# A change to a kernel

A Trainium2 kernel in raw Bass. Each change is traced through the code before it is run; then its result is given, and at the end why.

## The inputs

From the reference program:

~~~python
D_MODEL = 1024
BATCH = 1
SEQ = 256
DEPTH = 4
DEC_BATCH = 8
DEC_SEQ = 1
PAST_LEN = 256
PAGE_SIZE = 128
N_MIXERS = 3
N_RET_LAYERS = (DEPTH + 2) // 3
N_POOL_LAYERS = (DEPTH + 1) // 3
N_ATT_LAYERS = DEPTH // 3
RET_HEADS = 4
RET_DK = D_MODEL // RET_HEADS
RET_DV = 2 * D_MODEL // RET_HEADS
RET_CHUNK = 128
RET_IN = 2 * RET_HEADS * RET_DK + 2 * RET_HEADS * RET_DV
POOL_WINDOWS = (2, 4, 8, 16)
POOL_GROUPS = len(POOL_WINDOWS)
POOL_GW = D_MODEL // POOL_GROUPS
POOL_PREV = max(POOL_WINDOWS) - 1
ATT_GROUPS = ((128, 1), (512, 4), (2048, 16))
ATT_HEADS = 16
ATT_DH = D_MODEL // ATT_HEADS
ATT_IN = len(ATT_GROUPS) * 3 * ATT_HEADS * ATT_DH
FFN_HIDDEN = ((8 * D_MODEL + 3 * 256 - 1) // (3 * 256)) * 256
NORM_EPS = 1e-6
GN_EPS = 1e-5
NEG_INF = -1e30
kernel_name = 'hybrid_retention_pool_dilated_decoder_step'
_drawn_inputs = setup_inputs
def setup_inputs(seed: int = 0) -> dict:
    key = jax.random.key(seed)
    ks = jax.random.split(key, 16)
    d = D_MODEL
    def nrm(k, shape, scale=1.0):
        return jax.random.normal(k, shape, jnp.float32) * scale
    wb = [min(w, PAST_LEN) for (w, _) in ATT_GROUPS]
    return {
        'x_prompt': nrm(ks[0], (BATCH, SEQ, d)),
        'x_sample': nrm(ks[1], (DEC_BATCH, DEC_SEQ, d)),
        'state_ret': nrm(ks[2], (N_RET_LAYERS, DEC_BATCH, RET_HEADS, RET_DK, RET_DV)),
        'state_pool': nrm(ks[3], (N_POOL_LAYERS, DEC_BATCH, POOL_PREV, d)),
        'cache_kv_g0': nrm(ks[4], (N_ATT_LAYERS, DEC_BATCH, wb[0], 2, ATT_HEADS, ATT_DH)),
        'cache_kv_g1': nrm(ks[5], (N_ATT_LAYERS, DEC_BATCH, wb[1], 2, ATT_HEADS, ATT_DH)),
        'cache_kv_g2': nrm(ks[6], (N_ATT_LAYERS, DEC_BATCH, wb[2], 2, ATT_HEADS, ATT_DH)),
        'norm_gains': 1.0 + nrm(ks[7], (DEPTH, 4, d), 0.05),
        'w_in_ret': nrm(ks[8], (N_RET_LAYERS, d, RET_IN), d ** -0.5),
        'w_out_ret': nrm(ks[9], (N_RET_LAYERS, RET_HEADS * RET_DV, d), (RET_HEADS * RET_DV) ** -0.5),
        'w_grp_pool': nrm(ks[10], (N_POOL_LAYERS, POOL_GROUPS, POOL_GW, POOL_GW), POOL_GW ** -0.5),
        'scale_pool': 1.0 + nrm(ks[11], (N_POOL_LAYERS, d), 0.1),
        'w_in_attn': nrm(ks[12], (N_ATT_LAYERS, d, ATT_IN), d ** -0.5),
        'w_out_attn': nrm(ks[13], (N_ATT_LAYERS, d, d), d ** -0.5),
        'w_ffn_in': nrm(ks[14], (DEPTH, d, 2 * FFN_HIDDEN), d ** -0.5),
        'w_ffn_out': nrm(ks[15], (DEPTH, FFN_HIDDEN, d), FFN_HIDDEN ** -0.5),
    }
def setup_inputs(seed=0):
    import zlib
    import numpy as np
    out = dict(_drawn_inputs(seed))
    spreads = {}
    factors = {}
    for name, (base, spread) in spreads.items():
        noise = np.random.default_rng([zlib.crc32(name.encode()), seed]).standard_normal(out[name].shape)
        drawn = base * np.exp(spread * noise) if base else spread * noise
        out[name] = __import__('jax').numpy.asarray(drawn.astype(out[name].dtype))
    for name, factor in factors.items():
        out[name] = (out[name] * factor).astype(out[name].dtype)
    return out
~~~

## The kernel

This version passes the check below. Parts that the changes do not touch are left out, as marked.

~~~python
from contextlib import ExitStack
import numpy as np
import concourse.bass as bass
from concourse import mybir
F32 = mybir.dt.float32
F32R = mybir.dt.float32r
ALU = mybir.AluOpType
ACT = mybir.ActivationFunctionType
AX = mybir.AxisListType
P = 128
D = 1024
SEQ = 256
DECB = 8
T = SEQ + DECB
KD = D // P
# ... lines 16 to 18 left out
RH, RDK, RDV = 4, 256, 512
AH, ADH = 16, 64
# ... lines 21 to 25 left out
UC = 256
# ... lines 27 to 34 left out
def shape_tables():
# ... lines 36 to 56 left out
    att = np.zeros((P, ATT_TAB), np.float32)
    at = 0
    for c in range(2):
        for g, (w, dil) in enumerate(GROUPS):
# ... lines 61 to 65 left out
            at += (c + 1) * P
    for h in range(AH):
        att[:, at + h] = -s[0, h] * (P - n)
    b_new = np.full((P, AH), -1e30)
# ... lines 70 to 80 stand in the diff
     y_prompt, y_sample, ret_p, ret_s, pool_p, pool_s, kv0_p, kv0_s, kv1_p, kv1_s, kv2_p, kv2_s) = io
    caches, kv_p, kv_s = (cache0, cache1, cache2), (kv0_p, kv1_p, kv2_p), (kv0_s, kv1_s, kv2_s)
# ... lines 83 to 85 left out
    where = {}
    for sub in range(N_SUB):
# ... lines 88 to 124 left out
    for sub in range(N_SUB):
        end = where[sub + 1, "in"] if sub + 1 < N_SUB else NU
        whole = sub % 2 == 0 and sub // 2 % 3 == 0
        after = sub % 2 == 1 and sub // 2 % 3 == 0
# ... lines 129 to 131 left out
    pair_at = {}
    npair = 0
    for sub in range(N_SUB):
# ... lines 135 to 148 left out
    with ctx:
        def sb(name, shape, dt=F32, stack=ctx):
            return stack.enter_context(nc.sbuf_tensor(name, shape, dt))
        def sem(name):
            return ctx.enter_context(nc.semaphore(name))
        acc = ctx.enter_context(nc.psum_tensor("acc", [P, 4, 512], F32))
        mix = ctx.enter_context(nc.psum_tensor("mix", [P, 4, 512], F32))
# ... lines 156 to 160 left out
        sq = sb("sq", [P, KD, T])
        g_hi = sb("g_hi", [P, KD, T], F32R)
        g_lo = sb("g_lo", [P, KD, T], F32R)
# ... lines 164 to 166 left out
        rstd_post = sb("rstd_post", [P, T])
        rstd_pre = sb("rstd_pre", [P, T])
        ident, ones = tbase[:, 0:P], tbase[:, P:2 * P]
# ... lines 170 to 205 left out
        with ExitStack() as s:
            tatt = sb("tatt", [P, ATT_TAB], F32, s)
            aq = sb("aq", [P, 2, 3, 2, T], F32, s)
# ... lines 209 to 225 stand in the diff
        DT = tret[:, 0:RH * P].rearrange("p (h n) -> p h n", h=RH)
        XI = tret[:, RH * P:2 * RH * P].rearrange("p (h n) -> p h n", h=RH)
# ... lines 228 to 230 left out
        gT = sq[:, :, :].rearrange("p (r v) t -> p r v t", r=2)
        gstd, k_row = std, rstd_post[0:DECB, 0:RDK]
# ... lines 233 to 239 stand in the diff
        hi_split, lo_by_dve, lo_by_pool = sem("hi_split"), sem("lo_by_dve"), sem("lo_by_pool")
        unit_done, acc_read = sem("unit_done"), sem("acc_read")
# ... lines 242 to 244 left out
        ao_hi_ready, ao_lo_ready = sem("ao_hi_ready"), sem("ao_lo_ready")
# ... lines 246 to 269 left out
        prev_turned, prevT_ready, xn_ready, xn_turned, pout_ready, pool_stored = (
            sem("prev_turned"), sem("prevT_ready"), sem("xn_ready"), sem("xn_turned"), sem("pout_ready"),
# ... lines 272 to 278 stand in the diff
        srow_stored = [sem(f"srow_stored{i}") for i in range(2)]
# ... lines 280 to 285 stand in the diff
                        sem("dpv_read"))
# ... lines 287 to 298 left out
        def _(act):
            A = nc.scalar.activation
            def hi(u):
                if u >= NU:
                    return
                act.wait_ge(raw_landed[u % RAW], 16 * (u // RAW + 1))
                if u >= SPL:
                    act.wait_ge(unit_done, u - SPL + 1)
                A(w_hi[:, u % SPL, 0:size[u]], raw[:, u % RAW, 0:size[u]], ACT.Copy).then_inc(hi_split, 1)
            def pre_norm(sub):
                kind = 0 if sub % 2 == 0 else 2
# ... lines 310 to 463 left out
            def pool_mixer(sub):
                u0 = where[sub, "out"]
# ... lines 466 to 476 left out
                act.dma_start(pool_s[0, :, PREV - 1, :], pout[0:DECB, 1, :]).then_inc(pool_stored, 16)
                for g in range(4):
                    act.wait_ge(z_ready, g + 1)
                    A(g_hi[:, 2 * g:2 * g + 2, :], zf[:, g % 2], ACT.Copy).then_inc(z_hi_ready, 1)
                for p in range(4):
                    hi(u0 + p + 2)
                    post_square(sub, p)
# ... lines 484 to 503 stand in the diff
                    par = quad % 2
                    act.wait_ge(row_turned, n + 1)
                    dst = avrow[:, par, g] if kv else akrow
                    if kv == 0 and krows[0]:
                        act.wait_ge(kv_stored, 16 * krows[0])
                    if quad >= 2 and n % 6 == 0:
                        act.wait_ge(row_stored[par], 16 * 3 * (quad // 2))
                    if quad and n % 6 == 0:
                        act.wait_ge(srow_stored[1 - par], 16 * 6 * ((quad + 1) // 2))
                        act.wait_ge(new_in[1 - par], 16 * 6 * ((quad + 1) // 2))
                    A(dst, mix[:, 2, :].rearrange("p (c k) -> p c k", c=2), ACT.Copy)
                    A(srow[:, g, kv, :], mix[0:DECB, 3, 0:UC], ACT.Copy).then_inc(row_evac, 1)
                    act.wait_ge(row_evac, n + 1)
                    cols = slice(quad * UC, (quad + 1) * UC)
                    out = kv_p[g][0, 0].rearrange("w t h e -> w t (h e)")[:, kv, cols]
                    if g == 0:
                        src = dst[:, 1, :]
                    else:
                        out, src = out.rearrange("(c p) n -> p c n", p=P), dst
                    act.dma_start(out, src).then_inc(row_stored[par] if kv else kv_stored, 16)
                    if kv == 0:
                        krows[0] += 1
                    sout = kv_s[g][0, :, 0].rearrange("b t h e -> b t (h e)")[:, kv, cols]
                    act.dma_start(sout, srow[:, g, kv, :]).then_inc(srow_stored[par], 16)
                def exps(i):
# ... lines 529 to 583 stand in the diff
                for par in range(2):
                    act.wait_ge(row_stored[par], 16 * 6)
                    act.wait_ge(srow_stored[par], 16 * 12)
# ... lines 587 to 597 left out
            for j in range(6):
                act.wait_ge(fin_turned, j + 1)
                half = slice((j % 2) * 512, (j % 2) * 512 + 512)
                if j < 4:
                    A(rows_out[:, j // 2, half], mix[:, j, :], ACT.Copy).then_inc(fin_ready, 1)
# ... lines 603 to 609 left out
        def _(dve):
            TT, TS, STT = nc.vector.tensor_tensor, nc.vector.tensor_scalar, nc.vector.scalar_tensor_tensor
# ... lines 612 to 616 left out
            def link(ins):
                dve.wait_ge(dve_step, mark(ins))
            def wide(ap, n):
                return ap.unsqueeze(1).broadcast_to([ap.shape[0], n, ap.shape[-1]])
            def lo(u):
                if u >= NU or on_pool[u]:
                    return
                dve.wait_ge(hi_split, u + 1)
                TT(w_lo[:, u % SPL, 0:size[u]], raw[:, u % RAW, 0:size[u]],
                   w_hi[:, u % SPL, 0:size[u]].bitcast(F32), ALU.subtract).then_inc(lo_by_dve, 1)
            def pair_bank(pair):
                return acc[:, 2 * (pair % 2):2 * (pair % 2) + 2, 0:T]
# ... lines 629 to 792 left out
            def pool_mixer(sub):
# ... lines 794 to 805 left out
                for g, w in enumerate(WINDOWS):
                    pair = xn[:, 2 * g:2 * g + 2, :]
                    link(nc.vector.tensor_copy(pad[:, 0, :, 16:], pair[:, :, 0:SEQ]))
                    for lev in range(g + 1):
                        sh, src, dst = 2 ** lev, pad[:, lev % 2], pad[:, 1 - lev % 2, :, 16:]
                        if lev == g:
                            dst = wsum[:, :, 0:SEQ]
# ... lines 813 to 819 left out
                    TT(zf[:, g % 2], wsum[:], pair, ALU.subtract).then_inc(z_ready, 1)
                for p in range(4):
# ... lines 822 to 828 stand in the diff
                    a = 64 * (hh % 2)
# ... lines 830 to 911 stand in the diff
            for sub in range(N_SUB):
# ... lines 913 to 923 left out
        def _(pool):
            TT = nc.gpsimd.tensor_tensor
            def lo(u):
                if u >= NU or not on_pool[u]:
                    return
                pool.wait_ge(hi_split, u + 1)
                TT(w_lo[:, u % SPL, 0:size[u]], raw[:, u % RAW, 0:size[u]],
                   w_hi[:, u % SPL, 0:size[u]].bitcast(F32), ALU.subtract).then_inc(lo_by_pool, 1)
            def ret_mixer(sub):
                r = ret_subs.index(sub)
                u0 = where[sub, "in"]
# ... lines 935 to 952 left out
            def ffn(sub):
                lay = sub // 2
                u0 = where[sub, "in"]
                for j in range(KF // 2):
                    lo(u0 + 2 * j + 2)
                    pool.wait_ge(h_hi_ready, (KF // 2) * lay + j + 1)
                    TT(h_lo[:, 2 * j:2 * j + 2, :], hid[:, j % 2], h_hi[:, 2 * j:2 * j + 2, :].bitcast(F32),
                       ALU.subtract).then_inc(h_lo_ready, 1)
# ... lines 961 to 964 left out
            for sub in range(N_SUB):
                if sub % 2:
                    ffn(sub)
                elif sub == POOL_SUB:
                    pool.wait_ge(unit_done, where[sub, "in"])
                    nc.gpsimd.memset(pad[:], 0.0).then_inc(pad_zeroed, 1)
                    for g in range(4):
                        pool.wait_ge(z_hi_ready, g + 1)
                        TT(g_lo[:, 2 * g:2 * g + 2, :], zf[:, g % 2], g_hi[:, 2 * g:2 * g + 2, :].bitcast(F32),
                           ALU.subtract).then_inc(z_lo_ready, 1)
                    for p in range(4):
                        lo(where[sub, "out"] + p + 2)
# ... lines 977 to 984 stand in the diff
                    for p in range(4):
                        lo(where[sub, "out"] + p + 2)
# ... lines 987 to 989 left out
        def _(pe):
            MM, TR = nc.tensor.matmul, nc.tensor.transpose
            def proj(u, pair, x_hi, x_lo, ks, first=True, last=True, ready=None, at=0,
                     done=True, between=()):
                between = dict(enumerate(between))
# ... lines 995 to 998 left out
                if first and pair >= 2:
                    pe.wait_ge(acc_read, pair - 1)
# ... lines 1001 to 1020 left out
            def g_ready(sub):
                def wait(k):
                    pe.wait_ge(g_lo_ready, gbase(sub) + k + 1)
                return wait
# ... lines 1025 to 1030 left out
            def pre_stat(sub):
                column_sums([(sq[:, 0, :], (pre_summed, sub + 1)), (sq[:, 1, :], None)], stat)
# ... lines 1033 to 1064 left out
                def query(n):
                    g, b = 32 * r + n, n % 8
                    pe.wait_ge(st_updated, g + 1)
                    for vt in range(4):
                        for kt in range(2):
                            ins = MM(mix[:, 0, vt * 8 + b:vt * 8 + b + 1],
                                     st_out[:, g % 2, kt, vt * P:(vt + 1) * P],
                                     rq[:, (n // 8) % 2, kt, SEQ + b:SEQ + b + 1], start=(kt == 0), stop=(kt == 1))
                    ins.then_inc(qs_done, 1)
# ... lines 1074 to 1177 left out
            def ffn(sub):
                lay = sub // 2
                u0, uo = where[sub, "in"], where[sub, "out"]
                p0, po = pair_at[sub, "in"], pair_at[sub, "out"]
# ... lines 1182 to 1190 left out
            def pool_mixer(sub):
# ... lines 1192 to 1200 left out
                for bank in range(4):
                    for k in range(4):
                        a, b = (SEQ - PREV, SEQ) if bank < 2 else (SEQ, T)
                        ins = TR(mix[0:b - a, bank, k * P:(k + 1) * P], xn[:, 4 * (bank % 2) + k, a:b], ident)
                    ins.then_inc(xn_turned, 1)
                for g in range(4):
                    pe.wait_ge(z_lo_ready, g + 1)
# ... lines 1208 to 1222 stand in the diff
                        ins = TR(mix[0:DECB, 3, t * P:(t + 1) * P], src[:, t, SEQ:T], ident)
                    ins.then_inc(row_turned, 1)
                    turned[0] += 1
                def values(i):
                    quad, hh, c = i // 8, i % 8 // 2, i % 2
                    pe.wait_ge(pt_ready, i + 1)
                    if i:
                        pe.wait_ge(pv_read, i)
                    pe.wait_ge(row_evac, 6 * (quad + 1))
                    t = hh // 2
                    blocks = [(g, kb) for g in range(3) for kb in range(c + 1)]
                    for n, (g, kb) in enumerate(blocks):
                        ins = MM(mix[:, 1, 2 * P:3 * P], avrow[:, quad % 2, g, kb, t * P:(t + 1) * P],
                                 pT[:, n * P:(n + 1) * P], start=(n == 0), stop=(n == len(blocks) - 1))
                    ins.then_inc(pv_done, 1)
                def turn_probs(i):
                    n = 3 * (i % 2 + 1)
                    pe.wait_ge(p_ready, i + 1)
                    if i:
                        pe.wait_ge(pt_ready, i)
# ... lines 1243 to 1327 stand in the diff
                elif sub == POOL_SUB:
                    pool_mixer(sub)
                elif sub == ATT_SUB:
# ... lines 1331 to 1364 left out
~~~

## The check

Each version is built for the chip and then run in the instruction-level simulator with its race detector on. The run must end, and the outputs must be finite and agree with the reference within bounds. A version can fail by a data race, a semaphore race, a deadlock, NaN or inf, wrong values, a read of memory that it has not written, or a refusal by the build. The simulator fills memory that was never written with NaN and refuses most reads of bytes that still belong to an earlier tile.

## Change 1, to the kernel above

~~~diff
--- before.py
+++ after.py
@@ -70,11 +70,16 @@
     for h in range(AH):
         b_new[0:64, h] = -s[1, h] * 4.0 * (64 - n[0:64])
         b_new[64:80, h] = -s[2, h] * 16.0 * (16 - n[0:16])
-        b_new[96:99, h] = 0.0
+        b_new[list(NEW_ROW), h] = 0.0
     att[:, at + AH:at + 2 * AH] = b_new
+    at += 2 * AH
+    for b in range(DECB):
+        for j, g in enumerate((1, 1, 1, 1, 2, 2, 0, 1)):
+            att[[DECB * g + b, 32 + DECB * g + b], at + 8 * b + j] = 1.0
     return base, ret, pool, att
 RET_TAB = 2 * RH * P + RH + DECB
-ATT_TAB = 3 * P + 6 * P + 2 * AH
+NEW_ROW = (96, 112, 80)
+ATT_TAB = 3 * P + 6 * P + 2 * AH + 8 * DECB
 def trunk(nc, io):
     (x_prompt, x_sample, state_ret, state_pool, cache0, cache1, cache2, gains_d, w_in_ret, w_out_ret,
      w_grp, scale_pool, w_in_attn, w_out_attn, w_ffn_in, w_ffn_out, t_base, t_ret, t_pool, t_att,
@@ -209,17 +214,13 @@
             ak = sb("ak", [P, 2, 3, 2, T], F32, s)
             avrow = sb("avrow", [P, 2, 3, 2, UC], F32, s)
             srow = sb("srow", [DECB, 3, 2, UC], F32, s)
-            sc = sb("sc", [P, 2, 6 * P], F32, s)
+            sc0 = sb("sc0", [P, 3 * P], F32, s)
+            sc1 = sb("sc1", [P, 6 * P], F32, s)
             pT = sb("pT", [P, 6 * P], F32, s)
-            nmax = sb("nmax", [P, 2], F32, s)
-            lsum = sb("lsum", [P, 2], F32, s)
-            rl = sb("rl", [P, 2], F32, s)
             kc = sb("kc", [P, DECB, 2, UC], F32, s)
             vc = sb("vc", [P, DECB, 2, UC], F32, s)
-            dS = sb("dS", [P, 2, DECB, 4], F32, s)
-            dP = sb("dP", [32, 227], F32, s)
-            dPT = sb("dPT", [P, 2, 32], F32, s)
-            dst = sb("dst", [32, 4], F32, s)
+            qs = sb("qs", [P, UC], F32R, s)
+            qsel = sb("qsel", [P, 2, P], F32R, s)
         with ExitStack() as s:
             rows_out = sb("rows_out", [P, 2, D], F32, s)
             srows_out = sb("srows_out", [DECB, D], F32, s)
@@ -233,7 +234,19 @@
         av = sq[:, 0:2, :]
         akrow = sq[:, 4:6, 0:UC]
         dprod = sq[:, 2:4, 0:UC]
+        dP, dst = sq[0:32, 6, 0:UC], sq[0:32, 7, 2 * P:2 * P + 4]
+        dS = sq[:, 7, 0:64].rearrange("p (x b h) -> p x b h", x=2, b=DECB)
+        dPT = sq[:, 7, 64:128].rearrange("p (x n) -> p x n", x=2)
+        nmax, lsum, rl = rstd_post[:, 0:2], rstd_post[:, 2:4], rstd_post[:, 4:6]
+        qstage = sq[:, 7, 132:180].rearrange("p (t r) -> p t r", t=2)
+        sc = (sc0, sc1)
         TB = (tatt[:, 0:3 * P], tatt[:, 3 * P:9 * P])
+        def round_at(n):
+            m = n - 8
+            return 8 * (m // 9) + m % 9 if m >= 0 and m % 9 < 8 else None
+        def scores_in(i):
+            wide_bank = mix[:, 2:4, :] if i <= 24 else acc[:, 2 * (i % 2):2 * (i % 2) + 2, :]
+            return wide_bank.rearrange("p b n -> p (b n)")
         dbias = tatt[:, 9 * P:9 * P + 2 * AH].rearrange("p (x h) -> p x h", x=2)
         in_x, in_tab = sem("in_x"), sem("in_tab")
         raw_landed = [sem(f"raw_landed{i}") for i in range(RAW)]
@@ -272,7 +285,7 @@
             sem("pool_stored"))
         z_ready, z_hi_ready, z_lo_ready, pad_zeroed = (
             sem("z_ready"), sem("z_hi_ready"), sem("z_lo_ready"), sem("pad_zeroed"))
-        tab_att, cache_zeroed, cache_in = sem("tab_att"), sem("cache_zeroed"), sem("cache_in")
+        tab_att, cache_zeroed, kc_in, vc_in = sem("tab_att"), sem("cache_zeroed"), sem("kc_in"), sem("vc_in")
         row_turned, row_evac, kv_stored = sem("row_turned"), sem("row_evac"), sem("kv_stored")
         new_in = [sem(f"new_in{i}") for i in range(2)]
         row_stored = [sem(f"row_stored{i}") for i in range(2)]
@@ -280,6 +293,8 @@
         sc_done, sc_biased, max_ready, p_exp, rl_ready, p_ready = (
             sem("sc_done"), sem("sc_biased"), sem("max_ready"), sem("p_exp"), sem("rl_ready"), sem("p_ready"))
         pt_done, pt_ready, pv_done, pv_read = sem("pt_done"), sem("pt_ready"), sem("pv_done"), sem("pv_read")
+        qr_turned, qs_hi, qs_ready, qsel_ready = sem("qr_turned"), sem("qs_hi"), sem("qs_ready"), sem("qsel_ready")
+        q_staged = sem("q_staged")
         qb_done, qb_read, ds_ready, ds_turned, dmax_ready, dp_exp, dp_ready, dpt_done, dpt_ready, dpv_done, \
             dpv_read = (sem("qb_done"), sem("qb_read"), sem("ds_ready"), sem("ds_turned"), sem("dmax_ready"),
                         sem("dp_exp"), sem("dp_ready"), sem("dpt_done"), sem("dpt_ready"), sem("dpv_done"),
@@ -484,20 +499,20 @@
                 act.wait_ge(pool_stored, 48)
                 post_std(sub)
             def att_mixer(sub):
-                u0, p0 = where[sub, "in"], pair_at[sub, "in"]
-                act.wait_ge(cache_zeroed, 1)
+                u0, p0, uo = where[sub, "in"], pair_at[sub, "in"], where[sub, "out"]
+                act.wait_ge(cache_zeroed, 2)
                 act.dma_start(tatt[:], t_att).then_inc(tab_att, 16)
-                def caches_in(quad):
-                    for kv, buf in ((0, kc), (1, vc)):
-                        cols = slice(quad * UC, (quad + 1) * UC)
-                        def view(c):
-                            return c[0].rearrange("b w t h e -> w b t (h e)")[:, :, kv, cols]
-                        act.dma_start(buf[:, :, 0, :], view(cache0)).then_inc(cache_in, 16)
-                        v1 = cache1[0].rearrange("b (w s) t h e -> w b s t (h e)", s=4)[:, :, 0, kv, cols]
-                        act.dma_start(buf[0:64, :, 1, :], v1).then_inc(cache_in, 16)
-                        v2 = cache2[0].rearrange("b (w s) t h e -> w b s t (h e)", s=16)[:, :, 0, kv, cols]
-                        act.dma_start(buf[64:80, :, 1, :], v2).then_inc(cache_in, 16)
-                caches_in(0)
+                def cache_part(quad, kv):
+                    buf, landed = ((kc, kc_in), (vc, vc_in))[kv]
+                    cols = slice(quad * UC, (quad + 1) * UC)
+                    v0 = cache0[0].rearrange("b w t h e -> w b t (h e)")[:, :, kv, cols]
+                    act.dma_start(buf[:, :, 0, :], v0).then_inc(landed, 16)
+                    v1 = cache1[0].rearrange("b (w s) t h e -> w b s t (h e)", s=4)[:, :, 0, kv, cols]
+                    act.dma_start(buf[0:64, :, 1, :], v1).then_inc(landed, 16)
+                    v2 = cache2[0].rearrange("b (w s) t h e -> w b s t (h e)", s=16)[:, :, 0, kv, cols]
+                    act.dma_start(buf[64:80, :, 1, :], v2).then_inc(landed, 16)
+                cache_part(0, 0)
+                cache_part(0, 1)
                 krows = [0]
                 def row_out(n):
                     quad, g, kv = n // 6, n // 2 % 3, n % 2
@@ -529,55 +544,78 @@
                     c = i % 2
                     n = 3 * P * (c + 1)
                     act.wait_ge(max_ready, i + 1)
-                    A(sc[:, i % 2, 0:n], sc[:, i % 2, 0:n], ACT.Exp, bias=nmax[:, i % 2:i % 2 + 1],
+                    A(sc[i % 2][:, 0:n], sc[i % 2][:, 0:n], ACT.Exp, bias=nmax[:, i % 2:i % 2 + 1],
                       accum_out=lsum[:, i % 2:i % 2 + 1]).then_inc(p_exp, 1)
                     act.wait_ge(rl_ready, i + 1)
-                    A(sc[:, i % 2, 0:n], sc[:, i % 2, 0:n], ACT.Copy, scale=rl[:, i % 2:i % 2 + 1])\
+                    A(sc[i % 2][:, 0:n], sc[i % 2][:, 0:n], ACT.Copy, scale=rl[:, i % 2:i % 2 + 1])\
                         .then_inc(p_ready, 1)
                 def turned_out(i):
                     n = 3 * P * (i % 2 + 1)
                     act.wait_ge(pt_done, i + 1)
                     A(pT[:, 0:n], mix[:, 0:2, :].rearrange("p b n -> p (b n)")[:, 0:n], ACT.Copy)\
                         .then_inc(pt_ready, 1)
-                def decode(quad):
-                    act.wait_ge(dmax_ready, quad + 1)
-                    A(dP[:], mix[0:32, 2, 0:227], ACT.Exp, bias=dst[:, 0:1], accum_out=dst[:, 1:2])\
-                        .then_inc(dp_exp, 1)
+                def decode(quad, s):
+                    if s == 0:
+                        act.wait_ge(qr_turned, quad + 1)
+                        A(qs[0:3 * DECB, :], mix[0:3 * DECB, 2, 0:UC], ACT.Copy).then_inc(qs_hi, 1)
+                    if s <= 3:
+                        act.wait_ge(tab_att, 16)
+                        if quad or s:
+                            act.wait_ge(qb_done, 8 * quad + 2 * s)
+                        at = 9 * P + 2 * AH + 16 * s
+                        A(qsel[:].rearrange("p b (j r) -> p (b j) r", j=8),
+                          tatt[:, at:at + 16].unsqueeze(2).broadcast_to([P, 16, 16]), ACT.Copy).then_inc(qsel_ready, 1)
+                    if s == 5:
+                        act.wait_ge(dmax_ready, quad + 1)
+                        A(dP, mix[0:32, 2, 0:2 * P], ACT.Exp, bias=dst[:, 0:1], accum_out=dst[:, 1:2])\
+                            .then_inc(dp_exp, 1)
+                        if quad < 3:
+                            act.wait_ge(qb_read, 8 * quad + 8)
+                            cache_part(quad + 1, 0)
                 def new_rows(quad):
                     act.wait_ge(row_evac, 6 * (quad + 1))
+                    if quad:
+                        act.wait_ge(dpv_read, 2 * quad)
+                        cache_part(quad, 1)
                     for g in range(3):
                         for kv, buf in ((0, kc), (1, vc)):
-                            act.dma_start(buf[96 + g:97 + g, :, 1, :], srow[:, g, kv, :])\
+                            act.dma_start(buf[NEW_ROW[g]:NEW_ROW[g] + 1, :, 1, :], srow[:, g, kv, :])\
                                 .then_inc(new_in[quad % 2], 16)
-                for quad in range(5):
-                    for s in range(9):
-                        if quad == 4 and s > 8:
-                            break
-                        n = 9 * quad + s
-                        if quad < 4:
-                            hi(u0 + n + 2)
-                        prev_slot = n - 1
-                        if 0 <= prev_slot < 36 and prev_slot % 3:
-                            row_out(2 * (prev_slot // 3) + prev_slot % 3 - 1)
-                        if quad and s == 0:
-                            new_rows(quad - 1)
-                        if quad:
-                            if 1 <= s:
-                                turned_out(8 * (quad - 1) + s - 1)
-                            if s < 8:
-                                exps(8 * (quad - 1) + s)
-                            else:
-                                decode(quad - 1)
-                                if quad < 4:
-                                    act.wait_ge(dpv_read, quad)
-                                    caches_in(quad)
+                def ao_hi(k):
+                    A(g_hi[:, k, :], y[:, k, :], ACT.Copy).then_inc(ao_hi_ready, 1)
+                for n in range(36):
+                    quad, s = n // 9, n % 9
+                    hi(u0 + n + 2)
+                    if quad:
+                        decode(quad - 1, s)
+                    if n and (n - 1) % 3:
+                        row_out(2 * ((n - 1) // 3) + (n - 1) % 3 - 1)
+                    if quad and s == 0:
+                        new_rows(quad - 1)
+                    if round_at(n - 1) is not None:
+                        turned_out(round_at(n - 1))
+                    if round_at(n) is not None:
+                        exps(round_at(n))
+                row_out(23)
+                new_rows(3)
+                decode(3, 0)
+                for i in range(24, 32):
+                    if i < 31:
+                        exps(i + 1)
+                    turned_out(i)
+                    if i == 24:
+                        act.wait_ge(unit_done, u0 + 36)
+                        act.wait_ge(pv_read, 24)
+                        act.wait_ge(dpv_read, 6)
+                    if i < 30:
+                        ao_hi(i - 24)
+                    if i == 28:
+                        decode(3, 5)
                 act.wait_ge(kv_stored, 16 * 12)
-                for k in range(KD):
-                    if k == 0:
-                        act.wait_ge(pv_read, 32)
-                        act.wait_ge(dpv_read, 4)
-                    A(g_hi[:, k, :], y[:, k, :], ACT.Copy).then_inc(ao_hi_ready, 1)
-                uo = where[sub, "out"]
+                act.wait_ge(pv_read, 32)
+                act.wait_ge(dpv_read, 8)
+                for k in (6, 7):
+                    ao_hi(k)
                 for p in range(4):
                     hi(uo + p + 2)
                     post_square(sub, p)
@@ -822,7 +860,7 @@
                     lo(u0 + p + 2)
                     post_evac(sub, p, u0 + p)
             def att_mixer(sub):
-                u0, p0 = where[sub, "in"], pair_at[sub, "in"]
+                u0, p0, uo = where[sub, "in"], pair_at[sub, "in"], where[sub, "out"]
                 s_first = slopes()[0]
                 def pv_evac(i):
                     quad, hh, c = i // 8, i % 8 // 2, i % 2
@@ -830,82 +868,101 @@
                     dve.wait_ge(pv_done, i + 1)
                     nc.vector.tensor_copy(y[a:a + 64, 2 * quad + hh // 2, c * P:(c + 1) * P],
                                           mix[a:a + 64, 1, 2 * P:3 * P]).then_inc(pv_read, 1)
-                def scores(i):
+                def biased(i):
                     quad, hh, c = i // 8, i % 8 // 2, i % 2
                     n = 3 * P * (c + 1)
                     if i == 0:
                         dve.wait_ge(tab_att, 16)
                     dve.wait_ge(sc_done, i + 1)
-                    STT(sc[:, i % 2, 0:n], TB[c], -float(s_first[4 * quad + hh]),
-                        mix[:, 2:4, :].rearrange("p b n -> p (b n)")[:, 0:n], ALU.mult, ALU.add)\
-                        .then_inc(sc_biased, 1)
+                    STT(sc[i % 2][:, 0:n], TB[c], -float(s_first[4 * quad + hh]), scores_in(i)[:, 0:n],
+                        ALU.mult, ALU.add).then_inc(sc_biased, 1)
                     dve.wait_ge(sc_biased, i + 1)
-                    nc.vector.tensor_reduce(nmax[:, i % 2:i % 2 + 1], sc[:, i % 2, 0:n], AX.X, ALU.max,
+                    nc.vector.tensor_reduce(nmax[:, i % 2:i % 2 + 1], sc[i % 2][:, 0:n], AX.X, ALU.max,
                                             negate=True).then_inc(max_ready, 1)
+                def inverse(i):
                     dve.wait_ge(p_exp, i + 1)
                     nc.vector.reciprocal(rl[:, i % 2:i % 2 + 1], lsum[:, i % 2:i % 2 + 1]).then_inc(rl_ready, 1)
-                def decode(q):
-                    dve.wait_ge(cache_in, 16 * 6 * (q + 1))
-                    dve.wait_ge(new_in[q % 2], 16 * 6 * (q // 2 + 1))
-                    for b in range(DECB):
-                        dve.wait_ge(qb_done, 8 * q + b + 1)
-                        TT(dprod[:, 0, :], kc[:, b, 0, :], mix[:, 2 + b % 2, 0:UC], ALU.mult)
-                        TT(dprod[0:99, 1, :], kc[0:99, b, 1, :], mix[0:99, 2 + b % 2, UC:2 * UC], ALU.mult)\
-                            .then_inc(qb_read, 1)
-                        dve.wait_ge(qb_read, 8 * q + b + 1)
-                        nc.vector.tensor_reduce(dS[:, 0, b, :], dprod[:, 0, :].rearrange("p (h e) -> p h e", h=4),
-                                                AX.X, ALU.add)
-                        ins = nc.vector.tensor_reduce(dS[0:99, 1, b, :],
-                                                      dprod[0:99, 1, :].rearrange("p (h e) -> p h e", h=4),
-                                                      AX.X, ALU.add)
-                        link(ins)
-                    TT(dS[:, 0], dS[:, 0], wide(dbias[:, 0, 4 * q:4 * q + 4], DECB), ALU.add)
-                    TT(dS[0:99, 1], dS[0:99, 1], wide(dbias[0:99, 1, 4 * q:4 * q + 4], DECB), ALU.add)\
-                        .then_inc(ds_ready, 1)
-                    dve.wait_ge(ds_turned, q + 1)
-                    nc.vector.tensor_reduce(dst[:, 0:1], mix[0:32, 2, 0:227], AX.X, ALU.max, negate=True)\
-                        .then_inc(dmax_ready, 1)
-                    dve.wait_ge(dp_exp, q + 1)
-                    link(nc.vector.reciprocal(dst[:, 2:3], dst[:, 1:2]))
-                    TS(dP[:], dP[:], dst[:, 2:3], None, ALU.mult).then_inc(dp_ready, 1)
-                    dve.wait_ge(dpt_done, q + 1)
-                    nc.vector.tensor_copy(dPT[:, 0, :], mix[:, 3, 0:32])
-                    nc.vector.tensor_copy(dPT[0:99, 1, :], mix[0:99, 3, 32:64]).then_inc(dpt_ready, 1)
-                    dve.wait_ge(dpv_done, q + 1)
-                    for t in range(2):
+                def decode(q, s):
+                    if s == 0:
+                        dve.wait_ge(qs_hi, q + 1)
+                        TT(qs[32:32 + 3 * DECB, :], mix[0:3 * DECB, 2, 0:UC], qs[0:3 * DECB, :].bitcast(F32),
+                           ALU.subtract).then_inc(qs_ready, 1)
+                    if s == 1:
+                        dve.wait_ge(kc_in, 16 * 3 * (q + 1))
+                        dve.wait_ge(new_in[q % 2], 16 * 6 * (q // 2 + 1))
+                    if 1 <= s <= 4:
+                        for b in (2 * s - 2, 2 * s - 1):
+                            dve.wait_ge(qb_done, 8 * q + b + 1)
+                            TT(dprod, kc[:, b], mix[:, 2 + b % 2, :].rearrange("p (x n) -> p x n", x=2), ALU.mult)\
+                                .then_inc(qb_read, 1)
+                            dve.wait_ge(qb_read, 8 * q + b + 1)
+                            link(nc.vector.tensor_reduce(dS[:, :, b, :],
+                                                         dprod.rearrange("p x (h e) -> p x h e", h=4),
+                                                         AX.X, ALU.add))
+                    if s == 4:
+                        TT(dS, dS, dbias[:, :, 4 * q:4 * q + 4].unsqueeze(2).broadcast_to([P, 2, DECB, 4]),
+                           ALU.add).then_inc(ds_ready, 1)
+                    if s == 5:
+                        dve.wait_ge(ds_turned, q + 1)
+                        nc.vector.tensor_reduce(dst[:, 0:1], mix[0:32, 2, 0:2 * P], AX.X, ALU.max, negate=True)\
+                            .then_inc(dmax_ready, 1)
+                        dve.wait_ge(dp_exp, q + 1)
+                        link(nc.vector.reciprocal(dst[:, 2:3], dst[:, 1:2]))
+                        TS(dP, dP, dst[:, 2:3], None, ALU.mult).then_inc(dp_ready, 1)
+                    if s == 6:
+                        dve.wait_ge(vc_in, 16 * 3 * (q + 1))
+                        dve.wait_ge(dpt_done, q + 1)
+                        nc.vector.tensor_copy(sq[:, 7, 64:128], mix[:, 3, 2 * P:2 * P + 64])\
+                            .then_inc(dpt_ready, 1)
+                    if s >= 7:
+                        t = s - 7
+                        dve.wait_ge(dpv_done, 2 * q + t + 1)
                         for half in range(2):
                             a = 64 * half
-                            src = mix[a:a + 64, 2, 32 * t:32 * t + 32].rearrange("p (b h) -> p b h", h=4)
+                            src = mix[a:a + 64, 3, 320 + 32 * t:352 + 32 * t].rearrange("p (b h) -> p b h", h=4)
                             ins = nc.vector.tensor_copy(y[a:a + 64, 2 * q + t, SEQ:T], src[:, :, 2 * t + half])
-                    ins.then_inc(dpv_read, 1)
-                for quad in range(5):
-                    for s in range(9):
-                        n = 9 * quad + s
-                        if quad < 4:
-                            lo(u0 + n + 2)
-                            par, g, kind = quad % 2, s // 3, s % 3
-                            dve.wait_ge(unit_done, u0 + n + 1)
-                            if kind == 0:
-                                STT(aq[:, par, g], pair_bank(p0 + n), ADH ** -0.5, wide(rstd_pre[:], 2),
-                                    ALU.mult, ALU.mult).then_inc(acc_read, 1)
-                            else:
-                                TT(ak[:, par, g] if kind == 1 else av, pair_bank(p0 + n),
-                                   wide(rstd_pre[:], 2), ALU.mult).then_inc(acc_read, 1)
-                        if quad:
-                            a = 8 * (quad - 1) + s
-                            if s >= 2:
-                                pv_evac(a - 2)
-                            if s == 0 and quad >= 2:
-                                pv_evac(a - 1)
-                            if s < 8:
-                                scores(a)
-                        if quad and s == 8:
-                            decode(quad - 1)
-                pv_evac(31)
-                for k in range(KD):
+                        ins.then_inc(dpv_read, 1)
+                def ao_lo(k):
                     dve.wait_ge(ao_hi_ready, k + 1)
                     TT(g_lo[:, k, :], y[:, k, :], g_hi[:, k, :].bitcast(F32), ALU.subtract).then_inc(ao_lo_ready, 1)
-                uo = where[sub, "out"]
+                for n in range(36):
+                    quad, s = n // 9, n % 9
+                    lo(u0 + n + 2)
+                    if quad:
+                        decode(quad - 1, s)
+                    par, g, kind = quad % 2, s // 3, s % 3
+                    dve.wait_ge(unit_done, u0 + n + 1)
+                    if kind == 0:
+                        STT(aq[:, par, g], pair_bank(p0 + n), ADH ** -0.5, wide(rstd_pre[:], 2),
+                            ALU.mult, ALU.mult).then_inc(acc_read, 1)
+                    else:
+                        TT(ak[:, par, g] if kind == 1 else av, pair_bank(p0 + n),
+                           wide(rstd_pre[:], 2), ALU.mult).then_inc(acc_read, 1)
+                    if s == 7:
+                        dve.wait_ge(acc_read, p0 + n)
+                        if quad:
+                            dve.wait_ge(qr_turned, quad)
+                        nc.vector.tensor_copy(qstage.rearrange("p t (g b) -> p g t b", g=3),
+                                              aq[:, par, :, :, SEQ:T]).then_inc(q_staged, 1)
+                    if round_at(n - 2) is not None:
+                        pv_evac(round_at(n - 2))
+                    if round_at(n) is not None:
+                        biased(round_at(n))
+                        inverse(round_at(n))
+                decode(3, 0)
+                for i in range(24, 32):
+                    if i < 31:
+                        biased(i + 1)
+                    if i > 24:
+                        pv_evac(i - 1)
+                    if i < 31:
+                        inverse(i + 1)
+                    decode(3, i - 23)
+                    if i >= 26:
+                        ao_lo(i - 26)
+                pv_evac(31)
+                for k in (6, 7):
+                    ao_lo(k)
                 for p in range(4):
                     lo(uo + p + 2)
                     post_evac(sub, p, uo + p)
@@ -977,8 +1034,10 @@
                 elif sub == ATT_SUB:
                     pool.wait_ge(lo_by_pool, lo_count[where[sub, "in"] + 1])
                     pool.wait_ge(unit_done, where[sub, "in"])
-                    nc.gpsimd.memset(kc[64:96, :, 1, :], 0.0)
-                    nc.gpsimd.memset(vc[64:96, :, 1, :], 0.0).then_inc(cache_zeroed, 1)
+                    nc.gpsimd.memset(qs[:].bitcast(F32), 0.0).then_inc(cache_zeroed, 1)
+                    pool.wait_ge(cache_zeroed, 1)
+                    nc.gpsimd.memset(kc[64:P, :, 1, :], 0.0)
+                    nc.gpsimd.memset(vc[64:P, :, 1, :], 0.0).then_inc(cache_zeroed, 1)
                     pool.wait_ge(cache_zeroed, 1)
                     for n in range(36):
                         lo(where[sub, "in"] + n + 2)
@@ -1208,15 +1267,25 @@
                     proj(where[sub, "out"] + g, pair_at[sub, "out"] + g, g_hi, g_lo, [2 * g, 2 * g + 1])
             def att_mixer(sub):
                 u0, p0 = where[sub, "in"], pair_at[sub, "in"]
-                turned = [0]
+                uo, po = where[sub, "out"], pair_at[sub, "out"]
+                turned, scored = [0], [0]
+                def banks_free():
+                    if turned[0]:
+                        pe.wait_ge(row_evac, turned[0])
+                    if scored[0]:
+                        pe.wait_ge(sc_biased, min(scored[0], 25))
+                def decode_read(q, s):
+                    if s == 0:
+                        pe.wait_ge(qs_ready, q + 1)
+                    elif s <= 4:
+                        pe.wait_ge(qb_read, 8 * q + 2 * s)
+                    elif s == 5:
+                        pe.wait_ge(dp_exp, q + 1)
                 def turn_rows(m):
                     quad, g, kind = m // 9, m % 9 // 3, m % 3
                     src = ak[:, quad % 2, g] if kind == 1 else av
                     pe.wait_ge(acc_read, p0 + m + 1)
-                    if turned[0]:
-                        pe.wait_ge(row_evac, turned[0])
-                    if quad >= 1 and m % 9 == 1:
-                        pass
+                    banks_free()
                     for t in range(2):
                         for c in range(2):
                             TR(mix[:, 2, c * UC + t * P:c * UC + (t + 1) * P], src[:, t, c * P:(c + 1) * P], ident)
@@ -1243,85 +1312,100 @@
                     for j in range(n):
                         if j == 4:
                             pe.wait_ge(pv_read, i)
-                        ins = TR(mix[:, j // 4, (j % 4) * P:(j % 4 + 1) * P], sc[:, i % 2, j * P:(j + 1) * P], ident)
+                        ins = TR(mix[:, j // 4, (j % 4) * P:(j % 4 + 1) * P], sc[i % 2][:, j * P:(j + 1) * P], ident)
                     ins.then_inc(pt_done, 1)
                 def scores(i):
                     quad, hh, c = i // 8, i % 8 // 2, i % 2
                     a, t = 64 * (hh % 2), hh // 2
                     n = (c + 1) * P
-                    if i:
-                        pe.wait_ge(sc_biased, i)
-                    pe.wait_ge(row_evac, turned[0])
+                    if i <= 24:
+                        banks_free()
+                        pe.wait_ge(acc_read, p0 + 9 * quad + 8)
+                    else:
+                        pe.wait_ge(acc_read, p0 + 36)
+                        if i >= 27:
+                            pe.wait_ge(sc_biased, i - 1)
                     for g in range(3):
                         at = g * n
-                        ins = MM(mix[:, 2 + at // 512, at % 512:at % 512 + n],
-                                 aq[a:a + 64, quad % 2, g, t, c * P:(c + 1) * P],
+                        ins = MM(scores_in(i)[:, at:at + n], aq[a:a + 64, quad % 2, g, t, c * P:(c + 1) * P],
                                  ak[a:a + 64, quad % 2, g, t, 0:n], start=True, stop=True)
                     ins.then_inc(sc_done, 1)
-                def decode(q):
+                    scored[0] += 1
+                def decode(q, s):
                     par = q % 2
-                    pe.wait_ge(sc_biased, 8 * (q + 1))
-                    pe.wait_ge(row_evac, turned[0])
-                    for b in range(DECB):
-                        bank = 2 + b % 2
-                        if 8 * q + b - 1 > 0 and b >= 2:
-                            pe.wait_ge(qb_read, 8 * q + b - 1)
+                    banks_free()
+                    if s == 0:
+                        pe.wait_ge(q_staged, q + 1)
                         for t in range(2):
-                            def query(g):
-                                return aq[:, par, g, t, SEQ + b:SEQ + b + 1]
-                            MM(mix[:, bank, t * P:(t + 1) * P], query(0).broadcast_to([P, P]), ident,
+                            ins = TR(mix[0:3 * DECB, 2, t * P:(t + 1) * P], qstage[:, t], ident)
+                        ins.then_inc(qr_turned, 1)
+                    if s == 1:
+                        pe.wait_ge(qs_ready, q + 1)
+                    if 1 <= s <= 4:
+                        pe.wait_ge(qsel_ready, 4 * q + s)
+                        for b in (2 * s - 2, 2 * s - 1):
+                            MM(mix[:, 2 + b % 2, 0:UC], qsel[:, b % 2, 6 * 16:6 * 16 + 1].broadcast_to([P, P]), qs[:],
                                start=True, stop=True)
-                            cols = slice(UC + t * P, UC + (t + 1) * P)
-                            MM(mix[0:64, bank, cols], query(1).broadcast_to([P, 64]), ident, start=True, stop=True)
-                            MM(mix[64:96, bank, cols], query(2).broadcast_to([P, 32]), ident, start=True, stop=True)
-                            ins = MM(mix[96:99, bank, cols], aq[:, par, 0:3, t, SEQ + b], ident,
-                                     start=True, stop=True)
-                        ins.then_inc(qb_done, 1)
-                    pe.wait_ge(ds_ready, q + 1)
-                    TR(mix[0:32, 2, 0:P], dS[:, 0].rearrange("p b h -> p (b h)"), ident)
-                    TR(mix[0:32, 2, P:P + 99], dS[0:99, 1].rearrange("p b h -> p (b h)"), ident[0:99, 0:99])\
-                        .then_inc(ds_turned, 1)
-                    pe.wait_ge(dp_ready, q + 1)
-                    TR(mix[:, 3, 0:32], dP[:, 0:P], ident[0:32, 0:32])
-                    TR(mix[0:99, 3, 32:64], dP[:, P:P + 99], ident[0:32, 0:32]).then_inc(dpt_done, 1)
-                    pe.wait_ge(dpt_ready, q + 1)
-                    for b in range(DECB):
-                        for t in range(2):
-                            out = mix[:, 2, 32 * t + 4 * b:32 * t + 4 * b + 4]
-                            MM(out, vc[:, b, 0, t * P:(t + 1) * P], dPT[:, 0, 4 * b:4 * b + 4],
-                               start=True, stop=False)
-                            ins = MM(out, vc[0:99, b, 1, t * P:(t + 1) * P], dPT[0:99, 1, 4 * b:4 * b + 4],
-                                     start=False, stop=True)
-                    ins.then_inc(dpv_done, 1)
-                for quad in range(5):
-                    for s in range(9):
-                        n = 9 * quad + s
-                        if quad < 4:
-                            proj(u0 + n, p0 + n, g_hi, g_lo, KK, ready=g_ready(sub) if n == 0 else None)
-                            if n == 0:
-                                pre_stat(sub)
-                        if quad >= 2 and s == 0:
-                            pe.wait_ge(dpv_read, quad - 1)
-                        if 0 <= n - 1 < 36 and (n - 1) % 3:
-                            if quad and s > 0:
-                                pe.wait_ge(sc_biased, 8 * (quad - 1) + min(s, 8))
-                            turn_rows(n - 1)
-                        if quad:
-                            a = 8 * (quad - 1) + s
-                            if s >= 2:
-                                values(a - 2)
-                            if s == 0 and quad >= 2:
-                                values(a - 1)
-                            if s >= 1:
-                                turn_probs(a - 1)
-                            if s < 8:
-                                scores(a)
-                            else:
-                                decode(quad - 1)
+                            MM(mix[:, 2 + b % 2, UC:2 * UC], qsel[:, b % 2, :], qs[:], start=True, stop=True)\
+                                .then_inc(qb_done, 1)
+                    if s == 5:
+                        pe.wait_ge(ds_ready, q + 1)
+                        for x in range(2):
+                            ins = TR(mix[0:32, 2, x * P:(x + 1) * P], dS[:, x].rearrange("p b h -> p (b h)"), ident)
+                        ins.then_inc(ds_turned, 1)
+                    if s == 6:
+                        pe.wait_ge(dp_ready, q + 1)
+                        for x in range(2):
+                            ins = TR(mix[:, 3, 2 * P + 32 * x:2 * P + 32 * x + 32], dP[:, x * P:(x + 1) * P],
+                                     ident[0:32, 0:32])
+                        ins.then_inc(dpt_done, 1)
+                    if s >= 7:
+                        t = s - 7
+                        pe.wait_ge(dpt_ready, q + 1)
+                        for b in range(DECB):
+                            out = mix[:, 3, 320 + 32 * t + 4 * b:324 + 32 * t + 4 * b]
+                            for x in range(2):
+                                ins = MM(out, vc[:, b, x, t * P:(t + 1) * P], dPT[:, x, 4 * b:4 * b + 4],
+                                         start=(x == 0), stop=(x == 1))
+                        ins.then_inc(dpv_done, 1)
+                def ao_wait(k):
+                    pe.wait_ge(ao_lo_ready, k + 1)
+                for n in range(36):
+                    quad, s = n // 9, n % 9
+                    if n == 0:
+                        proj(u0, p0, g_hi, g_lo, KK, ready=g_ready(sub))
+                        pre_stat(sub)
+                    else:
+                        proj(u0 + n, p0 + n, g_hi, g_lo, KK,
+                             between=(lambda: decode(quad - 1, s),) if quad else ())
+                    if quad:
+                        decode_read(quad - 1, s)
+                    if n and (n - 1) % 3:
+                        turn_rows(n - 1)
+                    if round_at(n - 2) is not None:
+                        values(round_at(n - 2))
+                    if round_at(n - 1) is not None:
+                        turn_probs(round_at(n - 1))
+                    if round_at(n) is not None:
+                        scores(round_at(n))
+                turn_rows(35)
+                decode(3, 0)
+                for i in range(24, 32):
+                    if i < 31:
+                        scores(i + 1)
+                    if i > 24:
+                        values(i - 1)
+                    turn_probs(i)
+                    decode_read(3, i - 24)
+                    decode(3, i - 23)
+                    if i == 30:
+                        pe.wait_ge(sc_biased, 31)
+                        proj(uo, po, g_hi, g_lo, list(range(6)), last=False, ready=ao_wait, done=False)
                 values(31)
-                for p in range(4):
-                    proj(where[sub, "out"] + p, pair_at[sub, "out"] + p, g_hi, g_lo, KK,
-                         ready=(lambda k: pe.wait_ge(ao_lo_ready, k + 1)) if p == 0 else None)
+                pe.wait_ge(sc_biased, 32)
+                proj(uo, po, g_hi, g_lo, [6, 7], first=False, ready=ao_wait, at=6)
+                for p in range(1, 4):
+                    proj(uo + p, po + p, g_hi, g_lo, KK)
             for sub in range(N_SUB):
                 if sub % 2:
                     ffn(sub)
~~~

### Trace

1. Hunks in order.
   - Tables: `NEW_ROW = (96, 112, 80)`, 64 extra columns in `tatt`.
   - Buffers: `sc` becomes `sc0`/`sc1`. `dP`, `dS`, `dPT` and `dst` move into `sq` planes 6 and 7, where `qstage` is new. `nmax`, `lsum` and `rl` move into `rstd_post`. `qs` and `qsel` are new.
   - Helpers: `round_at`, and `scores_in` (mix banks 2:4 up to i=24, then acc).
   - Semaphores: `cache_in` splits into `kc_in` and `vc_in`. `qr_turned`, `qs_hi`, `qs_ready`, `qsel_ready` and `q_staged` are added.
   - ACT, DVE: decode is cut into stages s=0..8 spread over the next quad; the tail is i=24..31.
   - Pool: zeroes `qs`, `kc[64:P]`, `vc[64:P]`.
   - PE: decode is placed in `proj(..., between=...)`, with `decode_read` afterwards. The output projection is split into k 0..5 and 6..7.

2. Is the selection table right? With r = 8g+b, the table sets rows r and 32+r in column 8b+j. `qsel` expands j into partitions 16j..16j+15. Groups (1,1,1,1,2,2,0,1) give 0..63 g1, 64..95 g2, 96..111 g0, 112..127 g1. New rows 96, 112 and 80 lie in g0, g1 and g2. The j=6 column 96:97 selects g0 for the first half. Rows 0..23 hold the hi part and 32..55 the lo part, and other rows are zero from the memset. This is consistent.

3. Are bytes written before they are read? `kc[0:64,:,1]` comes from v1, 64..127 from the memset plus v2 and the new rows. `dS` is reduced over all 128 partitions and both halves. Unused rows carry -1e30 in `b_new`, so their exp is 0. `dP` has 256 columns, all from `mix[0:32, 2, 0:2 * P]`, written by two transposes. No NaN source appears.

4. Do the `sq` parts overlap? In plane 7: dS 0:64, dPT 64:128, qstage 132:180, dst 256:260, with T=264. dP is in plane 6. av is 0:2, dprod 2:4, akrow 4:6. They are disjoint. The SBUF total shrinks: about 7.6 KB is removed and 6.9 KB added.

5. Operands: the `qs[32:56]` subtract has one PSUM and one SBUF input, both at partition 0, and output at 32. `qsel`, `qs` are both F32R. The decode transposes have 24 or 32 rows or columns. No refusal is seen.

6. `qsel` reuse: ACT stage s waits `qb_done` 8q+2s before overwriting, and PE stage s waits `qsel_ready` 4q+s. For q=0: ACT s=0 writes at once, PE s=1 waits for 1, ACT s=1 waits for 2. Sound, with no cycle.

7. Rounds: n=8 gives i=0, n=15 gives 7, n=16 none, n=17 gives 8, n=35 gives 24. `scores(0)` waits `acc_read` p0+8, covering units 0..7, which hold every aq and ak. `aq` parity 0 is rewritten at n=18, after round 7 at n=15. Safe.

8. Deadlock at n=9? PE decode(0,0) waits for `row_evac` turned=4, given by ACT row_out at n=8. `qr_turned` then feeds ACT, then DVE `qs_ready`, then `decode_read`. `turn_rows(8)` follows, ACT row_out(5) gives 6, and `new_rows(0)` runs. The chain advances. In the tail, i=25 uses acc 2:4 after `acc_read` p0+36, and i=27 waits `sc_biased` 26, which includes round 25. The early output projection waits `sc_biased` 31 while `scores(31)` still holds acc 2:4, so it needs po even. The lines fixing `pair_at` are left out, but the shapes suggest even counts.

9. Mix banks 2 and 3 per decode stage: is each read finished before PE writes that bank again? At s=0, `pe.wait_ge(qs_ready, q + 1)` closes it. At s=1..4, `qb_read` 8q+2s closes it. At s=5, `dp_exp` covers both readers. For s=6, 7 and 8, `decode_read` has no branch.

10. Follow s=6, q=0, n=15. PE writes `mix[:, 3, 2 * P + 32 * x:...]`, bank 3 columns 256:320, and raises `dpt_done` to 1. DVE then runs `tensor_copy(sq[:, 7, 64:128], mix[:, 3, 2 * P:2 * P + 64])` on all partitions. After the projection PE issues `turn_rows(14)`, since 14 % 3 = 2. It transposes into `mix[0:DECB, 3, t * P:(t + 1) * P]`, bank 3 columns 0:256, partitions 0..7.
    Its waits are `acc_read` p0+15, raised by DVE at n=14 before this copy; `row_evac` of earlier turns, raised by ACT; and `sc_biased` 7, the round of n=14. None follows the copy. `dpt_ready` is first waited on by PE at s=7.

11. Do distinct columns save it? The PSUM page of the Trainium skill says two engines on one bank and one 32-partition quadrant at the same time raise PSUM_COLLISION, even at disjoint columns. The copy covers quadrant 0 of bank 3, which the transpose writes. `turn_probs` shows the guard: at `j == 4` it waits `pv_read` before writing bank 1 columns 0:128, although the pv area is columns 256:384. Such a wait is absent here. ACT row_out also reads `mix[0:DECB, 3, 0:UC]` with nothing ordering it against the DVE copy.

12. s=7 to s=8: PE writes columns 320:352 at n=16, and DVE reads them. PE's next bank 3 write is decode(0,8) in n=17. Between them `turn_probs(7)` waits `pv_read` 7, which is `pv_evac(6)`, issued on DVE at n=16 after the decode read. That closes this one.

13. s=8, n=17: PE finishes columns 352:384 with `dpv_done` 2 and then runs `turn_rows(16)`, since 16 % 3 = 1, again into bank 3 partitions 0..7. DVE reads `mix[a:a + 64, 3, 352:384]` after `dpv_done` 2. The `turn_rows` waits are `acc_read` p0+17 (DVE, n=16), `row_evac`, and `sc_biased` 8 (n=15). All precede the read, so it is unordered too.

14. Tail: `scores` leaves mix for acc. Decode(3,8) comes after `turn_probs(31)` waits `pv_read` 31, which is after DVE decode(3,7). No new gap there.

15. Weighing: arithmetic, space and progress hold up. The finding is bank 3 sharing at stages 6 and 8 of every quad but the last, where PE writes while DVE may still read and ACT also reads. The bytes are disjoint, so values would agree unless bank conflicts are judged. The check counts them, and the missing wait is present on every schedule. The forecast is a data race reported as a PSUM bank conflict, first at n=15. The remaining doubt is whether timing keeps the accesses apart and the detector judges only overlap.

Verdict before the run: it fails with a data race (chance of passing: 42 in 100).

### Result

The version failed with a data race.

~~~text
PsumBankConflict: PSUM bank conflict (core 0): PE WRITE(mix) and the earlier DVE READ(mix) both use PSUM bank 7, partitions 0-31, and nothing orders them: the earlier instruction is DVE instruction #485 and engine PE is only synchronized with DVE instructions through #482.
Prior Instruction I-3952 : DVE TensorCopy wait:S[dpt_done]>=1 out=[dt.float32@sq_set+1912:[[2112, 128], [1, 64]]] in=[dt.float32@mix_set+1792:[[2048, 128], [1, 64]]]  update:S[dpt_ready]++1
Current Instruction I-12682 :  PE Matmult out=[dt.float32@mix_set+1536:[[2048, 8], [1, 128]]] in=[dt.float32@tbase_set:[[258, 128], [1, 128]], dt.float32@sq_set+256:[[2112, 128], [1, 8]]] start_tensor_calc=True stop_tensor_calc=True is_transpose=True tile_size=(128, 32) tile_position=(0, 0) 
~~~

## Trying a fix

Steps 10 and 13 found it. I-3952 (#485) is the stage 6 copy, I-12682 the t=0 transpose of `turn_rows(14)`; PE knows DVE only through #482. `decode_read` must wait for stages 6 to 8. Apart from this, `ao_lo(5)` comes too late for the early projection; the forecast explains.

~~~diff
--- before.py
+++ after.py
@@ -959,6 +959,6 @@
                         inverse(i + 1)
                     decode(3, i - 23)
-                    if i >= 26:
-                        ao_lo(i - 26)
+                    if 25 <= i < 31:
+                        ao_lo(i - 25)
                 pv_evac(31)
                 for k in (6, 7):
@@ -1282,4 +1282,8 @@
                     elif s == 5:
                         pe.wait_ge(dp_exp, q + 1)
+                    elif s == 6:
+                        pe.wait_ge(dpt_ready, q + 1)
+                    else:
+                        pe.wait_ge(dpv_read, 2 * q + s - 6)
                 def turn_rows(m):
                     quad, g, kind = m // 9, m % 9 // 3, m % 3
~~~

The new waits put each bank 3 read before `turn_rows`, and ACT's read follows through `row_turned`. DVE reaches those reads without later PE work. A hidden deadlock goes too: at i=30 PE waits for `ao_lo(5)`, which stood behind `pv_evac(30)`, fed only by PE at i=31; it now runs at i=30, after `ao_hi(5)` at i=29. Left over are the parity of `po` and values of later quads, so a pass is likely but not sure. Chance of passing: 74 in 100.

The patched version deadlocked.

~~~text
DeadlockException: Deadlock detected!
simulate(): machine quiescent with 39 timeline(s) still parked — deadlock:
  core 0 I-14479: parked on DeviceAcquire { device: Engine { engine: PE, component: WAIT_STAGE }, role: OTHER, parts: DeviceParts { mask: 65535, mode: 0 } }
  core 0 I-14479: parked on SemWait { wait: SyncWait { sync_type: semaphore, id: 210, ant_name: Some("qsel_ready"), wait_mode: sem_ge_imm, wait_value: Some(14), wait_reg: None }, receive_overhead_ns: 29 }
  core 0 I-14480: parked on DeviceAcquire { device: Engine { engine: PE, component: WAIT_STAGE }, role: OTHER, parts: DeviceParts { mask: 65535, mode: 0 } }
  core 0 I-14481: parked on DeviceAcquire { device: Engine { engine: PE, component: WAIT_STAGE }, role: OTHER, parts: DeviceParts { mask: 65535, mode: 0 } }
[cut]
~~~

### A second try, on top of the first

The first fault no longer shows; another one that it hid now stops the run. The printed part of the message, which is cut, parks PE on `qsel_ready` 14. `decode(q, s)` on PE waits for 4q+s, so this is stage s=2 of quad 3, issued in the tail at i=25. ACT raises `qsel_ready` once in each of its stages 0 to 3: 12 times for quads 0 to 2, then once in `decode(3, 0)`, which makes 13. The new tail on ACT calls only `decode(3, 0)` and, at i=28, `decode(3, 5)`; stages 1 to 3 are never called. A repair has to fill `qsel` three more times. Calling `decode(3, i - 23)` in every round matches the DVE and PE tails, keeps stage 5 at i=28 and lets each fill wait for its `qb_done`.

~~~diff
--- before.py
+++ after.py
@@ -610,6 +610,5 @@
                     if i < 30:
                         ao_hi(i - 24)
-                    if i == 28:
-                        decode(3, 5)
+                    decode(3, i - 23)
                 act.wait_ge(kv_stored, 16 * 12)
                 act.wait_ge(pv_read, 32)
~~~

ACT stages 1, 2 and 3 now run at i=24, 25 and 26, waiting for `qb_done` 26, 28 and 30, which PE raises in the same rounds. `qsel_ready` reaches 14, 15 and 16 before PE asks for them one round later; the other ACT stages are empty except stage 5. No cycle is seen with `exps` or `ao_hi`. What remains are values never compared so far and the left-out parity of `po`. Chance of passing: 81 in 100.

The patched version passed the check.

The pass confirms that with both tries together the bank order holds and the tail ends; the patched version was not run on a chip. The `ao_lo` hunk was never tested alone: no run stopped on that deadlock. The `dpt_ready` and stage 8 `dpv_read` waits cure the conflict. The stage 7 wait adds order that step 12 found unneeded. So "`decode_read` must wait for stages 6 to 8" asks for more than the fault needs: the waits in stages 6 and 8 are enough. Reading `po` as even rests on left-out lines.

## Why change 1 failed

The deciding rule is in the message and on the PSUM page of the Trainium skill: two engines may not use one bank and 32-partition quadrant at once, even at disjoint columns. Before the change, decode was one block in which PE itself waited for `dpt_ready`, and `pe.wait_ge(dpv_read, quad - 1)` stood before the next quad's `turn_rows`.

The second fault breaks another rule: a wait for a count can end only if enough increments are issued that do not themselves depend on it. Before the change, PE's decode had no `qsel` to wait for.

A chip would be harmed whenever the accesses overlap: the page gives `PSUM_COLLISION` (status 1004) and mostly wrong data for the reader. How often they would overlap is not run.

The trace in hindsight. Steps 9 to 11 decided it. The result settles step 15's doubt about the detector. Step 13's second pair (s=8, n=17) is real by the code; no run showed it alone.

Step 8, "`row_evac` turned=4": m=1, 2, 4, 5, 7 are turned before `decode(0, 0)` at n=9, so it is 5.

Step 6, "Sound, with no cycle": this holds for quads 0 to 2, but the tail of ACT left out stages 1 to 3, and the first try's run stopped there.

Step 15, "progress hold up": besides that hang, PE at i=30 waited for `ao_lo_ready` 6, which DVE gave after `pv_evac(30)`, needing `values(30)` that PE issues later. No run showed this second deadlock, and the patched version no longer has it.

Step 8 has no basis in the printed lines for counts that make `po` even; they are left out.

To carry over. When a kernel's work is cut into stages interleaved with other users of a PSUM bank, check that each stage's reads and writes of it are ordered, by a direct wait or through other waits, against every access of another engine to that bank and quadrant, even at other columns. Recount each semaphore's increments separately where the final iterations have their own loop.
